# A change to a kernel

A Trainium2 kernel in Tile for eight cores. Each change is traced through the code before it is run; then its result is given, and at the end why.

## The inputs

From the reference program:

~~~python
D_MODEL = 1024
BATCH = 1
SEQ = 1024
DEPTH = 1
N_META = 16
GLA_WIDTH = D_MODEL // 2
GLA_HEADS = 4
GLA_DV = GLA_WIDTH // GLA_HEADS
GLA_DK = GLA_DV // 2
GLA_QK = GLA_HEADS * GLA_DK
GATE_RANK = 16
GATE_NORM = 16.0
CHUNK = 64
SUB = 16
CONV_CH = D_MODEL - GLA_WIDTH
CONV_K = 3
D_FF = 4 * D_MODEL
EPS = 1e-6
PROJ_SIZES = (GLA_QK, GLA_QK, GLA_WIDTH, GLA_WIDTH, GATE_RANK, CONV_CH, CONV_CH, CONV_CH)
PROJ_WIDTH = 2 * GLA_QK + 2 * GLA_WIDTH + GATE_RANK + 3 * CONV_CH
kernel_name = "hymba_gla_shortconv_block"
_first_inputs = setup_float32
_narrow_inputs = setup_float32
_drawn_inputs = setup_float32
def setup_float32(seed: int = 0) -> dict:
    key = jax.random.key(0)
    ks = jax.random.split(key, 14)
    n = jax.random.normal
    return {
        'x': n(ks[0], (BATCH, SEQ, D_MODEL), jnp.float32),
        'meta_tokens': n(ks[1], (N_META, D_MODEL), jnp.float32),
        'norm_mix_w': 1.0 + 0.01 * n(ks[2], (DEPTH, D_MODEL), jnp.float32),
        'w_in': n(ks[3], (DEPTH, D_MODEL, PROJ_WIDTH), jnp.float32) * D_MODEL ** -0.5,
        'w_gate_up': n(ks[4], (DEPTH, GATE_RANK, GLA_QK), jnp.float32) * GATE_RANK ** -0.5,
        'b_gate': 0.1 * n(ks[5], (DEPTH, GLA_QK), jnp.float32),
        'gla_norm_w': 1.0 + 0.01 * n(ks[6], (DEPTH, GLA_DV), jnp.float32),
        'conv_w': n(ks[7], (DEPTH, CONV_K, CONV_CH), jnp.float32) * CONV_K ** -0.5,
        'w_out': n(ks[8], (DEPTH, D_MODEL, D_MODEL), jnp.float32) * D_MODEL ** -0.5,
        'norm_mlp_w': 1.0 + 0.01 * n(ks[9], (DEPTH, D_MODEL), jnp.float32),
        'w_up': n(ks[10], (DEPTH, D_MODEL, D_FF), jnp.float32) * D_MODEL ** -0.5,
        'w_down': n(ks[11], (DEPTH, D_FF, D_MODEL), jnp.float32) * D_FF ** -0.5,
        'norm_final_w': 1.0 + 0.01 * n(ks[12], (D_MODEL,), jnp.float32),
    }
def setup_float32(seed=0):
    import zlib
    import numpy as np
    out = dict(_first_inputs(seed))
    spreads = {}
    factors = {'norm_mix_w': 4.48,
     'b_gate': 3.429,
     'gla_norm_w': 8.0,
     'norm_mlp_w': 7.164,
     'norm_final_w': 5.758}
    for name, (base, spread) in spreads.items():
        noise = np.random.default_rng([zlib.crc32(name.encode()), seed]).standard_normal(out[name].shape)
        drawn = base * np.exp(spread * noise) if base else spread * noise
        out[name] = jnp.asarray(drawn.astype(out[name].dtype))
    for name, factor in factors.items():
        out[name] = (out[name] * factor).astype(out[name].dtype)
    return out
def setup_float32(seed=0):
    out = dict(_narrow_inputs(seed))
    wider = {'norm_mix_w': 3.26, 'gla_norm_w': 12.0, 'norm_mlp_w': 7.97, 'norm_final_w': 6.48}
    for name, times in wider.items():
        mean = out[name].mean()
        out[name] = (mean + times * (out[name] - mean)).astype(out[name].dtype)
    return out
def setup_float32(seed=0):
    import zlib
    import numpy as np
    out = dict(_drawn_inputs(seed))
    spreads = {}
    factors = {}
    for name, (base, spread) in spreads.items():
        noise = np.random.default_rng([zlib.crc32(name.encode()), seed]).standard_normal(out[name].shape)
        drawn = base * np.exp(spread * noise) if base else spread * noise
        out[name] = jnp.asarray(drawn.astype(out[name].dtype))
    for name, factor in factors.items():
        out[name] = (out[name] * factor).astype(out[name].dtype)
    return out
def setup_inputs():
    return {k: jnp.asarray(v).astype(jnp.bfloat16) for k, v in setup_float32(0).items()}
~~~

## The kernel

This version passes the check below. Lines that stand in the diff are not repeated here, as marked.

~~~python
import ml_dtypes
import numpy as np
from concourse import bass, mybir
from concourse.libnrt import PhysicalAddress, get_dma_mask_from_physical, logical_to_physical_core_id
BF = mybir.dt.bfloat16
F32 = mybir.dt.float32
ALU = mybir.AluOpType
ACT = mybir.ActivationFunctionType
POOL = mybir.EngineType.Pool
# ... lines 10 to 16 stand in the diff
    for s in LEVELS:
        i = np.array([n * 2 * s + s + r for n in range(64 // (2 * s)) for r in range(s)])[None, :]
        cols.append((i // (2 * s) == j // (2 * s)) & ((j // s) % 2 == 0))
    cols.append(np.arange(64)[None, :] == j)
    m = np.concatenate(cols, axis=1).astype(np.float32)
    return np.concatenate([m, m], axis=0)
def _engines(mask, n, skip=0):
    es = [e for e in range(16) if mask >> e & 1][skip:skip + n]
    assert len(es) == n
    return sum(1 << e for e in es)
class Arm:
    def __init__(self, arm):
        self.rank = arm.logical % 8
        self.base = arm.logical - self.rank
        self.me = arm.pa.phys
    def to(self, rank, n=16, skip=0):
        ph = logical_to_physical_core_id(self.base + rank, 0, trn_type="TRN2")
        pa = PhysicalAddress.from_phys(ph)
        m = get_dma_mask_from_physical(self.me, ph)
        n = min(n, bin(m).count("1"))
        return n, dict(pid=pa.pnc, routing_id=pa.rid, dma_engine_mask=_engines(m, n, skip))
def kernel(tc, ins, outs):
    nc = tc.nc
    out = outs[0]
    PE, DVE, SC, GP, SP = nc.tensor, nc.vector, nc.scalar, nc.gpsimd, nc.sync
    ET = mybir.EngineType
    consts = np.concatenate([np.eye(128, dtype=np.float32), _masks()], axis=1)
    const_d = nc.inline_tensor(consts.astype(ml_dtypes.bfloat16), name="kconst")
# ... lines 45 to 53 stand in the diff
    peer_off = DVE.snap(128 - vj * 128)
    own_t = nc.s_assert_within(vj, 0, 1)
    peer_t = nc.s_assert_within(DVE.snap(1 - vj), 0, 1)
    x = ins["x"]
    w_in = ins["w_in"][0].rearrange("(k p) c -> p k c", p=128)
    w_up = ins["w_up"][0].rearrange("(k p) c -> p k c", p=128)
    w_out = ins["w_out"][0]
    w_down = ins["w_down"][0].rearrange("(i k p) c -> i p k c", p=128, k=4)
    import contextlib
    with contextlib.ExitStack() as es:
        pool = es.enter_context(tc.sbuf_pool(name="sbuf", bufs=1))
        rpool = es.enter_context(tc.sbuf_pool(name="rp", bufs=3))
        psum = es.enter_context(tc.psum_pool(name="ps", bufs=1))
        def sb(shape, dt, name, tag=None):
            return pool.tile(shape, dt, name=name, tag=tag or name)
# ... lines 69 to 84 stand in the diff
            for arm in tc.SwitchCoreId([POOL], n=128):
                a = Arm(arm)
                n, kw = a.to(a.rank ^ 1, 16)
                cc.remote_dma(dst, src, remote_sem=sem, **kw)
# ... lines 89 to 104 stand in the diff
        groups = {"gr": win_gr[:]}
        for nm, (b, o, _, w) in place.items():
# ... lines 107 to 140 stand in the diff
        ones_t = sb([128, 128], BF, "ones")
# ... lines 142 to 178 stand in the diff
            for k in range(8):
                PE.transpose(tpv[:, k, 0:n], hn[0:n, k * 128:(k + 1) * 128], ident[0:n, 0:n])
            for k in range(5, 8):
# ... lines 182 to 195 stand in the diff
            m = 16 if name == "gr" else 128
            for k in range(8):
# ... lines 198 to 237 stand in the diff
        kdm = sb([128, 16], BF, "kdm")
        DVE.tensor_mul(kd[:], ko, XE[:, 0, :])
        DVE.scalar_tensor_tensor(kdm[:], kT[:, 0:16], flag[:], de[:, 0:16], ALU.mult, ALU.mult)
# ... lines 241 to 275 stand in the diff
            PE.transpose(tp[:, t * 128:(t + 1) * 128], kd[:, t * 128:(t + 1) * 128], ident)
# ... lines 277 to 301 stand in the diff
            a = Arm(arm)
            s = a.rank >> 1
            cross = 0
            for s2 in range(s + 1, 4):
                same = (s2 >> 1) == (s >> 1)
                _, kw = a.to(2 * s2 + (a.rank & 1), 4, 0 if same else (0 if cross % 2 else 4))
                if not same:
                    cross += 1
                cc.remote_dma(sr[:, s, :], st[:], remote_sem=s_state, **kw)
            cc.wait_inc(s_state, 4 * s if s else 0, acquire=[sr[:]]) if s else None
        GP.memset(wup[0][0:1, 0, 0:1], 0.0)
        for h in range(2):
# ... lines 314 to 320 stand in the diff
        for l, s in enumerate(LEVELS):
            nb = 256 // (2 * s)
            ref = Bo.rearrange("p (n q) -> p n q", q=2 * s)[:, :, s - 1:s].unsqueeze(1).to_broadcast([128, 2, nb, s])
            DVE.tensor_tensor(Dl[:, l, :, :].rearrange("p h (n s) -> p h n s", s=s),
                              Bo.rearrange("p (n h s) -> p h n s", h=2, s=s), ref, ALU.subtract)
        SC.activation(El[:, :, 0, :], Dl[:, :, 0, :], ACT.Exp, scale=-1.0 / 16)
        SC.activation(El[:, :, 1, :], Dl[:, :, 1, :], ACT.Exp, scale=1.0 / 16)
        ql = sb([128, 6, 128], BF, "ql")
        qin0 = sb([128, 256], BF, "qin0")
        DVE.tensor_mul(qin0[:], qo[:], XE[:, 1, :])
        for l, s in enumerate(LEVELS):
            half = lambda ap, f: ap.rearrange("p (n f s) -> p n f s", f=2, s=s)[:, :, f, :]
            ns = lambda ap: ap.rearrange("p (n s) -> p n s", s=s)
            DVE.tensor_mul(half(kl[:, l, :], 0), half(ko, 0), ns(El[:, l, 0, :]))
            DVE.tensor_mul(ns(ql[:, l, :]), half(qo[:], 1), ns(El[:, l, 1, :]))
# ... lines 336 to 444 stand in the diff
        for i in range(4):
# ... lines 446 to 460 stand in the diff
        for gq in range(1, 4):
            for ft in range(4):
                ps = mm_ps()
# ... lines 464 to 517 stand in the diff
~~~

## The check

Each version is built for the chip and then run in the instruction-level simulator with its race detector on. The run must end, and the outputs must be finite and agree with the reference within bounds. A version can fail by a data race, a semaphore race, a deadlock, NaN or inf, wrong values, a read of memory that it has not written, or a refusal by the build. The simulator fills memory that was never written with NaN and refuses most reads of bytes that still belong to an earlier tile. Tile gives a tile its slot at its first write; tiles of one tag take their slots in the order in which the code first writes them, while other ready work may be reordered; a deadlock over slots is found when the kernel is built.

## Change 1, to the kernel above

~~~diff
--- before.py
+++ after.py
@@ -10,7 +10,14 @@
 EPS = 1e-6
 LEVELS = (32, 16, 8, 4, 2, 1)
 def input_shard_spec():
-    return {"w_up": (None, None, "hbm"), "w_down": (None, "hbm", None)}
+    return {
+        "x": (None, ("core_a", "core_b"), None),
+        "w_gate_up": (None, None, "hbm"),
+        "b_gate": (None, "hbm"),
+        "conv_w": (None, None, "hbm"),
+        "w_up": (None, None, "hbm"),
+        "w_down": (None, "hbm", None),
+    }
 def _masks():
     j = np.arange(64)[:, None]
     cols = []
@@ -45,9 +52,6 @@
     flag_np = np.zeros((8, 128, 1), np.float32)
     flag_np[0:2] = 1.0
     flag_d = nc.inline_tensor(flag_np, name="kflag")
-    spid = SP.partition_id()
-    sj = SP.snap(spid & 1)
-    ss_ = nc.s_assert_within(SP.snap(spid >> 1), 0, 3)
     vpid = DVE.partition_id()
     vj = DVE.snap(vpid & 1)
     own_off = DVE.snap(vj * 128)
@@ -69,16 +73,26 @@
         def mm_ps():
             return psum.tile([128, 512], F32, name="mm", tag="mm", bufs=3)
         sr = sb([128, 3, 132], F32, "sr")
+        hrec = sb([128, 2, 2], BF, "hrec")
         yown = sb([128, 8, 128], BF, "yown")
         hT2 = sb([128, 2, 8, 128], BF, "hT2")
-        prec = sb([128, 1024], F32, "prec")
-        g = sb([128, 8, 1024], BF, "g")
+        prec = [sb([128, 1024], F32, f"prec{t}") for t in range(2)]
+        g0 = sb([128, 3, 1024], BF, "g0")
+        g1 = sb([128, 4, 1024], BF, "g1")
+        xt = [sb([128, 1024], BF, f"xt{t}") for t in range(2)]
+        xe = sb([16, 1024], BF, "xe")
+        cst = sb([128, 128 + 256], BF, "cst")
+        crow = sb([8, 128], BF, "crow")
+        win_gr = sb([128, 8, 16], BF, "win_gr")
         DVE.memset(sr[:], 0.0)
         DVE.memset(sr[:, :, 128:129], 1.0)
+        DVE.memset(hrec[:], 0.0)
+        for t in range(2):
+            GP.memset(prec[t][:], 0.0)
         cc = es.enter_context(tc.collective(
             replica_groups=[list(range(8))],
-            shared_outs=[sr[:], yown[:], hT2[:], prec[:], g[:]], sems=6))
-        s_state, s_yc, s_yg, s_h, s_p, s_out = cc.sems
+            shared_outs=[sr[:], hrec[:], yown[:], hT2[:], prec[0][:], prec[1][:], g0[:], g1[:]], sems=11))
+        s_state, s_halo, s_yc, s_yg, s_h, s_p0, s_p1a, s_p1b, s_p1c, s_o0, s_o1 = cc.sems
         es.enter_context(tc.manual_schedule(engines={ET.SP, ET.PE, ET.Pool}))
         def pair_send(dst, src, sem, after=None):
             n = 16
@@ -89,16 +103,11 @@
             if after is not None:
                 GP.memset(after, 0.0)
             cc.wait_inc(sem, n, acquire=[dst])
-        cst = sb([128, 128 + 256], BF, "cst")
         flag = sb([128, 1], F32, "flag")
-        xt = [sb([128, 1024], BF, f"xt{t}") for t in range(2)]
-        xe = sb([18, 1024], BF, "xe")
         xo = sb([128, 1024], BF, "xo")
-        crow = sb([8, 128], BF, "crow")
         crow2 = sb([16, 128], BF, "crow2")
         wgu = sb([16, 128], BF, "wgu")
         wfb = sb([128, 1024], BF, "wfb")
-        win_gr = sb([128, 8, 16], BF, "win_gr")
         wbig = [sb([128, 8, 512], BF, f"win{i}", f"w8{i}") for i in range(3)]
         place = {"k": (0, 0, 256, 128), "q": (0, 128, 0, 128), "v": (0, 256, 512, 256), "cc": (1, 0, 2064, 256),
                  "cx": (1, 256, 2576, 256), "cb": (2, 0, 1552, 256), "g": (2, 256, 1024, 256)}
@@ -107,34 +116,30 @@
             groups[nm] = wbig[b][:, :, o:o + w]
         wout = [sb([128, 4, 1024], BF, f"wout{i}") for i in range(2)]
         wup = [sb([128, 8, 512], BF, f"wup{i}") for i in range(4)]
+        for t in range(2):
+            SP.dma_start(out=xt[t][:], in_=x[0, t * 128:(t + 1) * 128, :])
         SC.dma_start(out=cst[:], in_=const_d[:])
         SC.dma_start(out=crow[:], in_=ins["norm_mix_w"][0].rearrange("(k p) -> k p", p=128))
         SC.dma_start(out=win_gr[:], in_=w_in[:, :, 1536:1552])
-        GP.dma_start(out=xe[0:16, :], in_=ins["meta_tokens"][:, :])
+        SC.preload_act_table_set("natural_log_exp_and_others")
+        GP.dma_start(out=xe[:], in_=ins["meta_tokens"][:, :])
+        GP.dma_start(out=wgu[:], in_=ins["w_gate_up"][0, :, :])
+        GP.dma_start(out=crow2[9:10, :], in_=ins["b_gate"][:, :])
         GP.dma_start(out=crow2[0:8, :], in_=ins["norm_mlp_w"][0].rearrange("(k p) -> k p", p=128))
         GP.dma_start(out=crow2[8:9, :], in_=ins["gla_norm_w"][:, :])
-        tok0 = SP.snap(ss_ * 256)
-        halo0 = nc.s_assert_within(SP.snap((tok0 + 1022) & 1023), 0, 1022)
-        for t in range(2):
-            SP.dma_start(out=xt[t][:], in_=x[0, bass.ds(tok0 + t * 128, 128), :])
-        SP.dma_start(out=xe[16:18, :], in_=x[0, bass.ds(halo0, 2), :], cond=(spid > 1))
-        SP.dma_start(out=xe[16:18, :], in_=ins["meta_tokens"][14:16, :], cond=(spid < 2))
-        SP.dma_start(out=crow2[9:10, :], in_=ins["b_gate"][:, bass.ds(sj * 128, 128)])
-        SP.dma_start(out=wgu[:], in_=ins["w_gate_up"][0, :, bass.ds(sj * 128, 128)])
-        for k in range(3):
-            SP.dma_start(out=crow2[10 + 2 * k:12 + 2 * k, :],
-                         in_=ins["conv_w"][0, k, bass.ds(sj * 256, 256)].rearrange("(c p) -> c p", p=128))
+        GP.dma_start(out=crow2[10:16, :], in_=ins["conv_w"][0].rearrange("k (c p) -> (k c) p", p=128))
+        spid = SP.partition_id()
+        sj = SP.snap(spid & 1)
         for nm in ("k", "v", "q", "cc", "cx", "cb", "g"):
             _, _, start, w = place[nm]
             SP.dma_start(out=groups[nm], in_=w_in[:, :, bass.ds(sj * w + start, w)])
             if nm == "v":
                 SP.dma_start(out=flag[:], in_=flag_d[bass.ds(spid, 1), :, :].rearrange("o p f -> (o p) f"))
-        SP.dma_start(out=xo[:], in_=x[0, bass.ds(spid * 128, 128), :])
+        SP.dma_start(out=xo[:], in_=x[0, bass.ds(sj * 128, 128), :])
         for i, base in enumerate((512, 512, 0, 0)):
             off = (sj * 256 + base) if i % 2 == 0 else (base + 256 - sj * 256)
             SP.dma_start(out=wout[i // 2][:, 2 * (i % 2):2 * (i % 2) + 2, :],
                          in_=w_out[bass.ds(off, 256), :].rearrange("(k p) c -> p k c", p=128))
-        SC.preload_act_table_set("natural_log_exp_and_others")
         ident = cst[:, 0:128]
         mask_l = cst[:, 128:320].rearrange("p (l i) -> p l i", l=6)
         mask_d = cst[:, 320:384]
@@ -142,37 +147,38 @@
         DVE.memset(ones_t[:], 1.0 / 128)
         zero_t = sb([128, 512], BF, "zero")
         DVE.memset(zero_t[:], 0.0)
-        onesr = sb([128, 274], F32, "onesr")
+        onesr = sb([128, 272], F32, "onesr")
         DVE.memset(onesr[:], 1.0)
         eps = sb([128, 1], F32, "eps")
         DVE.memset(eps[:], EPS)
+        c80 = sb([128, 1], F32, "c80")
+        DVE.memset(c80[:], 80.0)
         kl = sb([128, 6, 256], BF, "kl")
         GP.memset(kl[:], 0.0)
         Hbz = sb([128, 2, 4, 128], BF, "Hbz")
         GP.memset(Hbz[:], 0.0)
         qin1 = sb([128, 2, 256], BF, "qin1")
         GP.memset(qin1[:], 0.0)
-        xT = sb([128, 8, 274], BF, "xT")
+        xT = sb([128, 8, 272], BF, "xT")
         junk = sb([128, 1024], BF, "junk")
-        junk2 = sb([128, 1024], BF, "junk2", "sg")
+        junk2 = sb([128, 512], BF, "junk2")
         col = sb([128, 8], F32, "col")
         col2 = sb([128, 16], F32, "col2")
-        cps = psum.tile([128, 1024], BF, name="cps", tag="O", bufs=1)
+        cps = psum.tile([128, 1024], BF, name="cps", tag="O0", bufs=1)
         PE.transpose(cps[:, 0:8], crow[:], ident[0:8, 0:8])
         DVE.tensor_copy(col[:], cps[:, 0:8])
-        def inv_pow(dst, src, power, n=128):
-            SC.activation(dst, src, ACT.Ln, bias=eps[0:n])
+        def inv_pow(dst, src, power, n=128, bias=None):
+            SC.activation(dst, src, ACT.Ln, bias=eps[0:n] if bias is None else bias)
             SC.activation(dst, dst, ACT.Exp, scale=-power)
         def norm_tile(src, n, off, idx, tag):
-            ssq = sb([128, 1], F32, f"ssq{idx}")
+            ssq = sb([128, 2], F32, f"ssq{idx}")
             rs = sb([128, 1], F32, f"rs{idx}")
-            hn = sb([128, 1024], BF, f"hn{idx}", f"hn{idx % 2}")
-            if idx == 1:
-                DVE.scalar_tensor_tensor(junk2[0:n, :], src[:], 1.0 / 1024, src[:], ALU.mult, ALU.mult,
-                                         accum_out=ssq[0:n])
-            else:
-                SC.activation(junk[0:n, :], src[:], ACT.Square, scale=1.0 / 32, accum_out=ssq[0:n])
-            inv_pow(rs[0:n], ssq[0:n], 0.5, n)
+            hn = sb([128, 1024], BF, f"hn{idx}")
+            SC.activation(junk[0:n, 0:512], src[:, 0:512], ACT.Square, scale=1.0 / 32, accum_out=ssq[0:n, 0:1])
+            DVE.scalar_tensor_tensor(junk2[0:n, :], src[:, 512:1024], 1.0 / 1024, src[:, 512:1024], ALU.mult, ALU.mult,
+                                     accum_out=ssq[0:n, 1:2])
+            DVE.tensor_scalar(ssq[0:n, 1:2], ssq[0:n, 1:2], EPS, None, ALU.add)
+            inv_pow(rs[0:n], ssq[0:n, 0:1], 0.5, n, bias=ssq[0:n, 1:2])
             DVE.tensor_scalar(hn[0:n, :], src[:], rs[0:n], None, ALU.mult)
             tp = psum.tile([128, 1024], BF, name="tpx", tag=tag, bufs=1)
             tpv = tp[:].rearrange("p (k t) -> p k t", k=8)
@@ -182,14 +188,14 @@
                 SC.activation(xT[:, k, off:off + n], tpv[:, k, 0:n], ACT.Copy, scale=col[:, k:k + 1])
             DVE.tensor_tensor(xT[:, 0:5, off:off + n], tpv[:, 0:5, 0:n],
                               col[:, 0:5].unsqueeze(2).to_broadcast([128, 5, n]), ALU.mult)
-        norm_tile(xt[0], 128, 18, 0, "tp")
-        norm_tile(xt[1], 128, 146, 1, "S")
-        norm_tile(xe, 18, 0, 2, "tp")
-        cps2 = psum.tile([128, 1024], BF, name="cps2", tag="O", bufs=1)
+        norm_tile(xt[0], 128, 16, 0, "tp")
+        norm_tile(xe, 16, 0, 2, "S1")
+        norm_tile(xt[1], 128, 144, 1, "S0")
+        cps2 = psum.tile([128, 1024], BF, name="cps2", tag="O1", bufs=1)
         PE.transpose(cps2[:, 0:16], crow2[:], ident[0:16, 0:16])
         DVE.tensor_copy(col2[:], cps2[:, 0:16])
         wmlp, gnw, bg = col2[:, 0:8], col2[:, 8:9], col2[:, 9:10]
-        cw = lambda k, ct: col2[:, 10 + 2 * k + ct:11 + 2 * k + ct]
+        dg = sb([128, 6, 128], BF, "dg")
         def proj(name, ct, lo, hi, dst=None):
             w = groups[name]
             ps = mm_ps()[:] if dst is None else dst
@@ -198,40 +204,39 @@
                 PE.matmul(ps[0:m, 0:hi - lo], lhsT=w[:, k, ct * 128:ct * 128 + m], rhs=xT[:, k, lo:hi],
                           start=(k == 0), stop=(k == 7))
             return ps
-        ps = proj("gr", 0, 0, 274)
-        grT = sb([16, 274], BF, "grT")
-        DVE.tensor_copy(grT[:], ps[0:16, 0:274])
-        ps = proj("k", 0, 0, 274)
-        kT = sb([128, 274], BF, "kT")
-        SC.activation(kT[:], ps[:, 0:274], ACT.Copy)
-        ko = kT[:, 18:274]
+        ps = proj("gr", 0, 0, 272)
+        grT = sb([16, 272], BF, "grT")
+        SC.activation(grT[:], ps[0:16, 0:272], ACT.Copy)
+        ps = proj("k", 0, 0, 272)
+        kT = sb([128, 272], BF, "kT")
+        SC.activation(kT[:], ps[:, 0:272], ACT.Copy)
+        ko = kT[:, 16:272]
         zps = mm_ps()
-        PE.matmul(zps[:, 0:274], lhsT=wgu[:], rhs=grT[:], start=True, stop=True)
-        za = sb([128, 274], F32, "za")
-        zm = sb([128, 274], F32, "zm")
-        SC.activation(za[:], zps[:, 0:274], ACT.Abs, bias=bg)
-        DVE.tensor_scalar(zm[:], zps[:, 0:274], bg, 0.0, ALU.add, ALU.min)
+        PE.matmul(zps[:, 0:272], lhsT=wgu[:], rhs=grT[:], start=True, stop=True)
+        za = sb([128, 272], F32, "za")
+        zm = sb([128, 272], F32, "zm")
+        SC.activation(za[:], zps[:, 0:272], ACT.Abs, bias=bg)
+        DVE.tensor_scalar(zm[:], zps[:, 0:272], bg, 0.0, ALU.add, ALU.min)
         SC.activation(za[:], za[:], ACT.Exp, scale=-1.0)
         SC.activation(za[:], za[:], ACT.Ln, bias=1.0)
-        gk = sb([128, 274], F32, "gk")
+        gk = sb([128, 272], F32, "gk")
         DVE.tensor_sub(gk[:], zm[:], za[:])
-        DVE.memset(gk[:, 16:18], 0.0)
-        B = sb([128, 274], F32, "B")
+        B = sb([128, 272], F32, "B")
         DVE.tensor_tensor_scan(B[:], onesr[:], gk[:], 0.0, ALU.mult, ALU.add)
-        Bo = B[:, 18:274]
+        Bo = B[:, 16:272]
         XD = sb([128, 3, 256], F32, "XD")
         XE = sb([128, 3, 256], BF, "XE")
         c4 = lambda ap: ap.rearrange("p (c i) -> p c i", c=4)
         Bend = c4(Bo)[:, :, 63:64]
         Bst = sb([128, 4], F32, "Bst")
         DVE.tensor_tensor(c4(XD[:, 0, :]), Bend.to_broadcast([128, 4, 64]), c4(Bo), ALU.subtract)
-        DVE.tensor_copy(Bst[:, 0:1], B[:, 17:18])
+        DVE.tensor_copy(Bst[:, 0:1], B[:, 15:16])
         DVE.tensor_copy(Bst[:, 1:4], c4(Bo)[:, 0:3, 63])
         dm = sb([128, 24], F32, "dm")
         de = sb([128, 24], F32, "de")
-        DVE.tensor_scalar(dm[:, 0:16], B[:, 0:16], -1.0, B[:, 17:18], ALU.mult, ALU.add)
+        DVE.tensor_scalar(dm[:, 0:16], B[:, 0:16], -1.0, B[:, 15:16], ALU.mult, ALU.add)
         DVE.tensor_tensor(dm[:, 16:20], c4(Bo)[:, :, 63], Bst[:], ALU.subtract)
-        DVE.tensor_tensor(dm[:, 20:21], Bo[:, 255:256], B[:, 17:18], ALU.subtract)
+        DVE.tensor_tensor(dm[:, 20:21], Bo[:, 255:256], B[:, 15:16], ALU.subtract)
         SC.activation(XE[:, 0, :], XD[:, 0, :], ACT.Exp, scale=1.0 / 16)
         SC.activation(de[:, 0:21], dm[:, 0:21], ACT.Exp, scale=1.0 / 16)
         kd = sb([128, 256], BF, "kd")
@@ -241,35 +246,27 @@
         vs = sb([128, 2, 256], BF, "vs")
         vm = sb([16, 256], BF, "vm")
         for t in range(3):
-            n, off = (128, 18 + 128 * t) if t < 2 else (16, 0)
+            n, off = (128, 16 + 128 * t) if t < 2 else (16, 0)
             ps = mm_ps()
             for k in range(8):
                 PE.matmul(ps[0:n, 0:256], lhsT=xT[:, k, off:off + n], rhs=groups["v"][:, k, :],
                           start=(k == 0), stop=(k == 7))
             SC.activation(vs[:, t, :] if t < 2 else vm[:], ps[0:n, 0:256], ACT.Copy)
-        ps = proj("q", 0, 18, 274)
+        ps = proj("q", 0, 16, 272)
         qo = sb([128, 256], BF, "qo")
         SC.activation(qo[:], ps[:, 0:256], ACT.Copy, scale=0.125)
         ysc = sb([128, 2, 128], BF, "ysc")
         ysg = sb([128, 2, 128], BF, "ysg")
+        uu = sb([128, 2, 258], BF, "uu")
+        uh = sb([128, 2, 2], BF, "uh")
         def conv_cc(ct):
-            ps = proj("cc", ct, 0, 274)
+            ps = proj("cc", ct, 0, 272)
             ccs = sb([128, 258], BF, f"ccs{ct}")
-            SC.activation(ccs[:], ps[:, 16:274], ACT.Copy)
+            SC.activation(ccs[:], ps[:, 14:272], ACT.Copy)
             return ccs
         def conv_cx(ct, ccs):
-            ps = proj("cx", ct, 0, 274)
-            u = sb([128, 258], F32, f"u{ct}")
-            DVE.tensor_mul(u[:], ccs[:], ps[:, 16:274])
-            t0 = sb([128, 256], F32, f"t0{ct}")
-            SC.activation(t0[:], u[:, 2:258], ACT.Copy, scale=cw(2, ct))
-            DVE.scalar_tensor_tensor(t0[:], u[:, 1:257], cw(1, ct), t0[:], ALU.mult, ALU.add)
-            DVE.scalar_tensor_tensor(t0[:], u[:, 0:256], cw(0, ct), t0[:], ALU.mult, ALU.add)
-            return t0
-        def conv_cb(ct, t0):
-            ps = proj("cb", ct, 18, 274)
-            DVE.tensor_mul(ysc[:, ct, :], t0[:, bass.ds(peer_off, 128)], ps[:, bass.ds(peer_off, 128)])
-            DVE.tensor_mul(yown[:, ct, :], t0[:, bass.ds(own_off, 128)], ps[:, bass.ds(own_off, 128)])
+            ps = proj("cx", ct, 0, 272)
+            DVE.tensor_mul(uu[:, ct, :], ccs[:], ps[:, 14:272])
         ccs0 = conv_cc(0)
         tp = psum.tile([128, 1024], BF, name="tpk", tag="tp", bufs=1)
         for t in range(2):
@@ -277,25 +274,25 @@
         PE.transpose(tp[0:16, 256:384], kdm[:], ident)
         kTs = sb([128, 2, 128], BF, "kTs")
         kTmeta = sb([16, 128], BF, "kTmeta")
-        DVE.tensor_copy(kTs[:].rearrange("p t d -> p (t d)"), tp[:, 0:256])
-        DVE.tensor_copy(kTmeta[:], tp[0:16, 256:384])
-        kv = psum.tile([128, 2, 512], F32, name="kv", tag="S", bufs=1)
+        SC.activation(kTs[:].rearrange("p t d -> p (t d)"), tp[:, 0:256], ACT.Copy)
+        SC.activation(kTmeta[:], tp[0:16, 256:384], ACT.Copy)
+        kv = [psum.tile([128, 512], F32, name=f"kv{i}", tag=f"S{i}", bufs=1) for i in range(2)]
         for h in range(2):
             hs = slice(h * 64, h * 64 + 64)
             vh = slice(h * 128, h * 128 + 128)
-            PE.matmul(kv[hs, 0, 256:384], lhsT=kTmeta[:, hs], rhs=vm[:, vh], start=True, stop=True)
+            PE.matmul(kv[0][hs, 256:384], lhsT=kTmeta[:, hs], rhs=vm[:, vh], start=True, stop=True)
             for c in range(4):
                 par, t = c % 2, c // 2
                 pr = slice(par * 64, par * 64 + 64)
-                PE.matmul(kv[hs, par, t * 128:t * 128 + 128], lhsT=kTs[pr, t, hs], rhs=vs[pr, t, vh],
+                PE.matmul(kv[par][hs, t * 128:t * 128 + 128], lhsT=kTs[pr, t, hs], rhs=vs[pr, t, vh],
                           start=True, stop=True)
         H = sb([128, 4, 128], F32, "H")
         st = sb([128, 132], F32, "st")
         DVE.memset(st[:, 129:132], 0.0)
-        DVE.tensor_copy(H[:, 0, :], kv[:, 0, 256:384])
+        SC.activation(H[:, 0, :], kv[0][:, 256:384], ACT.Copy)
         for c in range(4):
             dst = H[:, c + 1, :] if c < 3 else st[:, 0:128]
-            DVE.scalar_tensor_tensor(dst, H[:, c, :], de[:, 16 + c:17 + c], kv[:, c % 2, (c // 2) * 128:(c // 2) * 128 + 128],
+            DVE.scalar_tensor_tensor(dst, H[:, c, :], de[:, 16 + c:17 + c], kv[c % 2][:, (c // 2) * 128:(c // 2) * 128 + 128],
                                      ALU.mult, ALU.add)
         DVE.tensor_copy(st[:, 128:129], de[:, 20:21])
         for arm in tc.SwitchCoreId([POOL], n=128):
@@ -314,7 +311,7 @@
             hs = slice(h * 64, h * 64 + 64)
             SC.activation(Hbz[hs, h, :, :], H[hs, :, :], ACT.Copy)
         DVE.tensor_tensor(c4(XD[:, 1, :]), c4(Bo), Bst[:].unsqueeze(2).to_broadcast([128, 4, 64]), ALU.subtract)
-        DVE.tensor_scalar(XD[:, 2, :], Bo, B[:, 17:18], None, ALU.subtract)
+        DVE.tensor_scalar(XD[:, 2, :], Bo, B[:, 15:16], None, ALU.subtract)
         SC.activation(XE[:, 1:3, :], XD[:, 1:3, :], ACT.Exp, scale=1.0 / 16)
         Dl = sb([128, 6, 2, 128], F32, "Dl", "big1")
         El = sb([128, 6, 2, 128], BF, "El")
@@ -336,109 +333,129 @@
         for h in range(2):
             hs = slice(h * 64, h * 64 + 64)
             DVE.tensor_mul(qin1[hs, h, :], qo[hs, :], XE[hs, 2, :])
-        t00 = conv_cx(0, ccs0)
-        conv_cb(0, t00)
+        for i in range(6):
+            DVE.tensor_scalar(dg[:, i, :], ident, col2[:, 10 + i:11 + i], None, ALU.mult)
         ccs1 = conv_cc(1)
-        t01 = conv_cx(1, ccs1)
-        conv_cb(1, t01)
-        pair_send(yown[:, 2:4, :], ysc[:], s_yc, after=wup[1][0:1, 0, 0:1])
-        gps = mm_ps()
-        for h in range(2):
-            proj("g", h, 18, 274, dst=gps[:, h * 256:(h + 1) * 256])
-        gm = sb([128, 512], F32, "gm")
-        sg = sb([128, 512], F32, "sg", "sg")
-        DVE.tensor_scalar(gm[:], gps[:], -80.0, None, ALU.max)
-        SC.activation(gm[:], gm[:], ACT.Exp, scale=-1.0)
-        SC.activation(gm[:], gm[:], ACT.Ln, bias=1.0)
-        SC.activation(gm[:], gm[:], ACT.Exp, scale=-1.0)
-        DVE.scalar_tensor_tensor(sg[:], gps[:], gnw, gm[:], ALU.mult, ALU.mult)
+        conv_cx(0, ccs0)
+        conv_cx(1, ccs1)
+        DVE.tensor_copy(uh[:], uu[:, :, 256:258])
+        for arm in tc.SwitchCoreId([POOL], n=128):
+            a = Arm(arm)
+            if a.rank < 6:
+                _, kw = a.to(a.rank + 2, 2)
+                cc.remote_dma(hrec[:], uh[:], remote_sem=s_halo, **kw)
+            if a.rank > 1:
+                cc.wait_inc(s_halo, 2, acquire=[hrec[:]])
+        DVE.scalar_tensor_tensor(uu[:, :, 0:2], uu[:, :, 0:2], flag[:], hrec[:], ALU.mult, ALU.add)
         A = sb([128, 2, 6, 2, 32], BF, "A")
         Ad = sb([128, 2, 2, 64], BF, "Ad")
-        S = psum.tile([128, 2, 512], F32, name="S", tag="S", bufs=1)
-        Sl = S[:, :, 0:384].rearrange("p h (l t i) -> p h l t i", l=6, t=2)
-        Sd = S[:, :, 384:512].rearrange("p h (t i) -> p h t i", t=2)
+        S = [psum.tile([128, 512], F32, name=f"S{i}", tag=f"S{i}", bufs=1) for i in range(2)]
+        Sl = [t_[:, 0:384].rearrange("p (l t i) -> p l t i", l=6, t=2) for t_ in S]
+        Sd = [t_[:, 384:512].rearrange("p (t i) -> p t i", t=2) for t_ in S]
         for h in range(2):
             hs = slice(h * 64, h * 64 + 64)
             for c in range(4):
                 par, t = c % 2, c // 2
                 pr = slice(par * 64, par * 64 + 64)
                 cs = slice(c * 64, c * 64 + 64)
-                PE.matmul(Sd[pr, h, t, :], lhsT=kT[hs, 18 + c * 64:82 + c * 64], rhs=qo[hs, cs], start=True, stop=True)
+                PE.matmul(Sd[h][pr, t, :], lhsT=kT[hs, 16 + c * 64:80 + c * 64], rhs=qo[hs, cs], start=True, stop=True)
                 for l in range(6):
-                    PE.matmul(Sl[pr, h, l, t, :], lhsT=kl[hs, l, cs], rhs=ql[hs, l, c * 32:c * 32 + 32],
+                    PE.matmul(Sl[h][pr, l, t, :], lhsT=kl[hs, l, cs], rhs=ql[hs, l, c * 32:c * 32 + 32],
                               start=True, stop=True)
-        O = psum.tile([128, 2, 512], F32, name="O", tag="O", bufs=1)
-        Ov = O[:, :, 0:256].rearrange("p a (h t i) -> p a h t i", h=2, t=2)
+            DVE.tensor_tensor(A[:, h], Sl[h], mask_l.unsqueeze(2).to_broadcast([128, 6, 2, 32]), ALU.mult)
+            DVE.tensor_tensor(Ad[:, h], Sd[h], mask_d.unsqueeze(1).to_broadcast([128, 2, 64]), ALU.mult)
+        cbp = mm_ps()
+        for ct in range(2):
+            proj("cb", ct, 16, 272, dst=cbp[:, ct * 256:(ct + 1) * 256])
+        cbs = sb([128, 2, 256], BF, "cbs")
+        SC.activation(cbs[:].rearrange("p c t -> p (c t)"), cbp[:], ACT.Copy)
+        cvp = mm_ps()
+        cv = cvp[:].rearrange("p (c t) -> p c t", c=2)
+        for ct in range(2):
+            for k in range(3):
+                PE.matmul(cv[:, ct, :], lhsT=dg[:, 2 * k + ct, :], rhs=uu[:, ct, k:k + 256], start=(k == 0), stop=(k == 2))
+        DVE.tensor_mul(ysc[:], cv[:, :, bass.ds(peer_off, 128)], cbs[:, :, bass.ds(peer_off, 128)])
+        DVE.tensor_mul(yown[:, 0:2, :], cv[:, :, bass.ds(own_off, 128)], cbs[:, :, bass.ds(own_off, 128)])
+        pair_send(yown[:, 2:4, :], ysc[:], s_yc, after=wup[1][0:1, 0, 0:1])
+        O = [psum.tile([128, 512], F32, name=f"O{i}", tag=f"O{i}", bufs=1) for i in range(2)]
+        Ov = [t_[:, 0:256].rearrange("p (h t i) -> p h t i", h=2, t=2) for t_ in O]
         for par in range(2):
-            PE.matmul(O[:, par, 0:256], lhsT=zero_t[:, 0:128], rhs=zero_t[:, 0:256], start=True, stop=False,
+            PE.matmul(O[par][:, 0:256], lhsT=zero_t[:, 0:128], rhs=zero_t[:, 0:256], start=True, stop=False,
                       skip_group_check=True)
         def omm(o, lhsT, rhs, stop=False):
             PE.matmul(o, lhsT=lhsT, rhs=rhs, start=False, stop=stop, skip_group_check=True)
         for h in range(2):
             for c in range(4):
-                omm(Ov[:, c % 2, h, c // 2, :], Hbz[:, h, c, :], qin0[:, c * 64:c * 64 + 64])
-        for h in range(2):
-            DVE.tensor_tensor(A[:, h], Sl[:, h], mask_l.unsqueeze(2).to_broadcast([128, 6, 2, 32]), ALU.mult)
-            DVE.tensor_tensor(Ad[:, h], Sd[:, h], mask_d.unsqueeze(1).to_broadcast([128, 2, 64]), ALU.mult)
+                omm(Ov[c % 2][:, h, c // 2, :], Hbz[:, h, c, :], qin0[:, c * 64:c * 64 + 64])
         for h in range(2):
             for c in range(4):
                 par, t = c % 2, c // 2
                 pr = slice(par * 64, par * 64 + 64)
                 v = vs[pr, t, h * 128:(h + 1) * 128]
-                omm(Ov[:, par, h, t, :], v, Ad[pr, h, t, :])
+                omm(Ov[par][:, h, t, :], v, Ad[pr, h, t, :])
                 for l, s in enumerate(LEVELS):
-                    omm(Ov[:, par, h, t, :].rearrange("p (n f s) -> p n f s", f=2, s=s)[:, :, 1, :], v,
+                    omm(Ov[par][:, h, t, :].rearrange("p (n f s) -> p n f s", f=2, s=s)[:, :, 1, :], v,
                         A[pr, h, l, t, :].rearrange("p (n s) -> p n s", s=s))
-        MX = psum.tile([128, 2, 512], F32, name="MX", tag="S", bufs=1)
-        mx = MX[:].rearrange("p a b -> p (a b)")
-        for b in range(2):
-            PE.matmul(mx[:, b * 512:(b + 1) * 512], lhsT=zero_t[:, 0:128], rhs=zero_t[:], start=True, stop=False,
-                      skip_group_check=True)
-        for m in range(8):
-            PE.matmul(mx[:, m * 128:(m + 1) * 128], lhsT=xo[:, m * 128:(m + 1) * 128], rhs=ident,
-                      start=False, stop=False, skip_group_check=True)
-        def out_proj(ks):
-            for m in range(8):
-                for k in ks:
-                    PE.matmul(mx[:, m * 128:(m + 1) * 128], lhsT=wout[k // 4][:, k % 4, m * 128:(m + 1) * 128],
-                              rhs=yown[:, k, :], start=False, stop=(k == 7), skip_group_check=True)
         P1 = sb([128, 128], F32, "P1")
         Pb = sb([128, 128], BF, "Pb")
         DVE.scalar_tensor_tensor(P1[:], sr[:, 0, 0:128], sr[:, 1, 128:129], sr[:, 1, 0:128], ALU.mult, ALU.add)
         DVE.scalar_tensor_tensor(Pb[:], P1[:], sr[:, 2, 128:129], sr[:, 2, 0:128], ALU.mult, ALU.add)
         for h in range(2):
             for par in range(2):
-                omm(Ov[:, par, h, :, :], Pb[:], qin1[:, h, :].rearrange("p (t a i) -> p a t i", t=2, a=2)[:, par],
+                omm(Ov[par][:, h, :, :], Pb[:], qin1[:, h, :].rearrange("p (t a i) -> p a t i", t=2, a=2)[:, par],
                     stop=(h == 1))
-        out_proj((0, 1))
         sq = sb([128, 2, 256], BF, "sq")
-        SC.activation(sq[:], O[:, :, 0:256], ACT.Square)
+        for par in range(2):
+            SC.activation(sq[:, par, :], O[par][:, 0:256], ACT.Square)
+        gps = mm_ps()
+        for h in range(2):
+            proj("g", h, 16, 272, dst=gps[:, h * 256:(h + 1) * 256])
+        gm = sb([128, 512], F32, "gm")
+        sg = sb([128, 512], F32, "sg")
+        SC.activation(gm[:], gps[:], ACT.Relu, bias=c80[:])
+        SC.activation(gm[:], gm[:], ACT.Exp, scale=-1.0, bias=c80[:])
+        SC.activation(gm[:], gm[:], ACT.Ln, bias=1.0)
+        SC.activation(gm[:], gm[:], ACT.Exp, scale=-1.0)
+        DVE.scalar_tensor_tensor(sg[:], gps[:], gnw, gm[:], ALU.mult, ALU.mult)
         ms = mm_ps()
         PE.matmul(ms[:], lhsT=ones_t[:], rhs=sq[:].rearrange("p h t -> p (h t)"), start=True, stop=True)
+        MX = [psum.tile([128, 512], F32, name=f"MX{i}", tag=f"S{i}", bufs=1) for i in range(2)]
+        mx = lambda m: MX[m // 4][:, (m % 4) * 128:(m % 4) * 128 + 128]
+        for b in range(2):
+            PE.matmul(MX[b][:], lhsT=zero_t[:, 0:128], rhs=zero_t[:], start=True, stop=False, skip_group_check=True)
+        for m in range(8):
+            PE.matmul(mx(m), lhsT=xo[:, m * 128:(m + 1) * 128], rhs=ident, start=False, stop=False,
+                      skip_group_check=True)
+        def out_proj(ks):
+            for m in range(8):
+                for k in ks:
+                    PE.matmul(mx(m), lhsT=wout[k // 4][:, k % 4, m * 128:(m + 1) * 128],
+                              rhs=yown[:, k, :], start=False, stop=(k == 7), skip_group_check=True)
+        out_proj((0, 1))
         out_proj((2, 3))
-        rg = sb([128, 512], F32, "rg", "hn0")
-        inv_pow(rg[:], ms[:], 0.5)
-        rgv = rg[:].rearrange("p (a h t i) -> p a h t i", a=2, h=2, t=2)
+        rg = sb([128, 2, 256], F32, "rg")
+        so = sb([128, 2, 256], F32, "so")
+        inv_pow(rg[:].rearrange("p a t -> p (a t)"), ms[:], 0.5)
         sgv = sg[:].rearrange("p (h t a i) -> p a h t i", h=2, t=2, a=2)
-        for a_ in range(2):
-            DVE.tensor_mul(rgv[:, a_], rgv[:, a_], sgv[:, a_])
-        for h in range(2):
-            DVE.tensor_mul(ysg[:, h, :].rearrange("p (a i) -> p a i", a=2), rgv[:, :, h, bass.ds(peer_t, 1), :].rearrange("p a o i -> p (a o) i"),
-                           Ov[:, :, h, bass.ds(peer_t, 1), :].rearrange("p a o i -> p (a o) i"))
-        for h in range(2):
-            DVE.tensor_mul(yown[:, 4 + h, :].rearrange("p (a i) -> p a i", a=2), rgv[:, :, h, bass.ds(own_t, 1), :].rearrange("p a o i -> p (a o) i"),
-                           Ov[:, :, h, bass.ds(own_t, 1), :].rearrange("p a o i -> p (a o) i"))
+        for par in range(2):
+            DVE.tensor_mul(so[:, par, :].rearrange("p (h t i) -> p h t i", h=2, t=2), sgv[:, par], Ov[par])
+        pick = lambda tile, t: tile[:].rearrange("p a (h t i) -> p h t a i", h=2, t=2)[:, :, bass.ds(t, 1)].rearrange(
+            "p h o a i -> p (h o) a i")
+        y4 = lambda ap: ap.rearrange("p h (a i) -> p h a i", a=2)
+        DVE.tensor_mul(y4(ysg[:]), pick(rg, peer_t), pick(so, peer_t))
+        DVE.tensor_mul(y4(yown[:, 4:6, :]), pick(rg, own_t), pick(so, own_t))
         pair_send(yown[:, 6:8, :], ysg[:], s_yg, after=wup[2][0:1, 0, 0:1])
         out_proj((4, 5))
         out_proj((6, 7))
         mT = sb([128, 8, 128], BF, "mT")
-        mx8 = mx.rearrange("p (k t) -> p k t", k=8)
-        DVE.tensor_tensor(hT2[:, 0, 0:4, :], mx8[:, 0:4, :], wmlp[:, 0:4].unsqueeze(2).to_broadcast([128, 4, 128]), ALU.mult)
-        for m in range(4, 8):
-            SC.activation(hT2[:, 0, m, :], mx8[:, m, :], ACT.Copy, scale=wmlp[:, m:m + 1])
+        m4 = lambda b: MX[b][:].rearrange("p (k t) -> p k t", k=4)
+        DVE.tensor_tensor(hT2[:, 0, 0:4, :], m4(0), wmlp[:, 0:4].unsqueeze(2).to_broadcast([128, 4, 128]), ALU.mult)
+        for m in (4, 5):
+            SC.activation(hT2[:, 0, m, :], mx(m), ACT.Copy, scale=wmlp[:, m:m + 1])
+        DVE.tensor_tensor(hT2[:, 0, 6:8, :], m4(1)[:, 2:4, :], wmlp[:, 6:8].unsqueeze(2).to_broadcast([128, 2, 128]), ALU.mult)
         pair_send(hT2[:, 1, :, :], hT2[:, 0, :, :], s_h, after=wup[3][0:1, 0, 0:1])
-        DVE.tensor_copy(mT[:, 0:4, :], mx8[:, 0:4, :])
-        SC.activation(mT[:, 4:8, :], mx8[:, 4:8, :], ACT.Copy)
+        DVE.tensor_copy(mT[:, 0:4, :], m4(0))
+        SC.activation(mT[:, 4:8, :], m4(1), ACT.Copy)
         for i in range(4):
             SP.dma_start(out=wup[i][:], in_=w_up[:, :, i * 512:(i + 1) * 512])
         wdn = [sb([128, 4, 1024], BF, f"wdn{i}", f"w8{i}" if i < 3 else None) for i in range(4)]
@@ -446,15 +463,16 @@
             SP.dma_start(out=wdn[i][:], in_=w_down[i])
         SP.dma_start(out=wfb[:], in_=ins["norm_final_w"][:].partition_broadcast(128))
         U = sb([128, 2, 16, 128], BF, "U")
-        for ft in range(4):
-            for sl in range(2):
-                ps = mm_ps()
+        tiles = (own_t, peer_t)
+        for sl in range(2):
+            ps = mm_ps()
+            for ft in range(4):
                 for k in range(8):
-                    PE.matmul(ps[:, 0:128], lhsT=wup[0][:, k, ft * 128:(ft + 1) * 128], rhs=hT2[:, sl, k, :],
+                    PE.matmul(ps[:, ft * 128:(ft + 1) * 128], lhsT=wup[0][:, k, ft * 128:(ft + 1) * 128], rhs=hT2[:, sl, k, :],
                               start=(k == 0), stop=(k == 7))
-                r = rpool.tile([128, 256], F32, name="relu")
-                SC.activation(r[:, 0:128], ps[:, 0:128], ACT.Relu)
-                DVE.tensor_mul(U[:, sl, ft, :], r[:, 0:128], r[:, 0:128])
+            r = rpool.tile([128, 512], F32, name="relu")
+            SC.activation(r[:], ps[:], ACT.Relu)
+            DVE.tensor_mul(U[:, bass.ds(tiles[sl], 1), 0:4, :].rearrange("p o f t -> p (o f t)"), r[:], r[:])
         tp = psum.tile([128, 1024], BF, name="tph", tag="tp", bufs=1)
         for k in range(8):
             PE.transpose(tp[:, k * 128:(k + 1) * 128], mT[:, k, :], ident)
@@ -464,54 +482,72 @@
                 for k in range(8):
                     PE.matmul(ps[:, 0:256].rearrange("p (a b) -> p a b", a=2), lhsT=wup[gq][:, k, ft * 128:(ft + 1) * 128],
                               rhs=hT2[:, :, k, :], start=(k == 0), stop=(k == 7))
-                r = rpool.tile([128, 256], F32, name="relu")
-                SC.activation(r[:], ps[:, 0:256], ACT.Relu)
-                rv = r[:].rearrange("p (a b) -> p a b", a=2)
-                DVE.tensor_mul(U[:, :, 4 * gq + ft, :], rv, rv)
+                r = rpool.tile([128, 512], F32, name="relu")
+                SC.activation(r[:, 0:256], ps[:, 0:256], ACT.Relu)
+                for sl in range(2):
+                    rv = r[:, sl * 128:(sl + 1) * 128]
+                    DVE.tensor_mul(U[:, bass.ds(tiles[sl], 1), 4 * gq + ft, :].rearrange("p o t -> p (o t)"), rv, rv)
         h = sb([128, 1024], F32, "h", "big1")
         DVE.tensor_copy(h[:], tp[:])
         ssh = sb([128, 1], F32, "ssh")
         r2 = sb([128, 1], F32, "r2")
         SC.activation(junk[:], h[:], ACT.Square, scale=1.0 / 32, accum_out=ssh[:])
         inv_pow(r2[:], ssh[:], 1.0)
-        DP = psum.tile([128, 2, 512], F32, name="DP", tag="O", bufs=1)
         psnd = sb([128, 1024], F32, "psnd")
-        for n in range(2):
-            for f in range(16):
-                PE.matmul(DP[:, n, :], lhsT=U[:, 1, f, :], rhs=wdn[f // 4][:, f % 4, n * 512:(n + 1) * 512],
-                          start=(f == 0), stop=(f == 15))
-            if n == 0:
-                SC.activation(psnd[:, 0:512], DP[:, 0, :], ACT.Copy)
+        h2 = sb([128, 1024], F32, "h2")
+        y = [sb([128, 1024], BF, f"y{t}") for t in range(2)]
+        plans = (
+            (((0, 512), (512, 512)), ((0, 1024, s_p0),)),
+            (((0, 512), (512, 384), (896, 128)), ((0, 512, s_p1a), (512, 384, s_p1b), (896, 128, s_p1c))),
+        )
+        def part_send(t, lo, w, sem):
+            ns = slice(lo, lo + w)
+            for arm in tc.SwitchCoreId([POOL], n=128):
+                a = Arm(arm)
+                if a.rank & 1 != t:
+                    _, kw = a.to(a.rank ^ 1, 16)
+                    cc.remote_dma(prec[t][:, ns], psnd[:, ns], remote_sem=sem, **kw)
+                else:
+                    cc.wait_inc(sem, 16, acquire=[prec[t][:, ns]])
+        for t in range(2):
+            sfs = sb([128, 4], F32, f"sfs{t}")
+            pre = sb([128, 1024], F32, "pre")
+            blocks, sends = plans[t]
+            done = 0
+            for bi, (lo, w) in enumerate(blocks):
+                ns = slice(lo, lo + w)
+                dn = mm_ps()[:, 0:w]
+                for f in range(16):
+                    PE.matmul(dn, lhsT=U[:, t, f, :], rhs=wdn[f // 4][:, f % 4, ns], start=(f == 0), stop=(f == 15))
+                SC.activation(psnd[:, ns], dn, ACT.Copy)
+                DVE.scalar_tensor_tensor(pre[:, ns], dn, r2[:], h[:, ns], ALU.mult, ALU.add)
+                for slo, sw, sem in sends:
+                    if slo + sw == lo + w:
+                        part_send(t, slo, sw, sem)
+            for bi, (lo, w) in enumerate(blocks):
+                ns = slice(lo, lo + w)
+                DVE.scalar_tensor_tensor(h2[:, ns], prec[t][:, ns], r2[:], pre[:, ns], ALU.mult, ALU.add)
+                SC.activation(junk[:, ns], h2[:, ns], ACT.Square, scale=1.0 / 32, accum_out=sfs[:, bi:bi + 1])
+                DVE.tensor_mul(h2[:, ns], h2[:, ns], wfb[:, ns])
+            rf = sb([128, 1], F32, f"rf{t}")
+            n = len(blocks)
+            DVE.tensor_scalar(sfs[:, 3:4], sfs[:, 0:1], EPS, None, ALU.add)
+            if n == 3:
+                DVE.tensor_add(sfs[:, 3:4], sfs[:, 3:4], sfs[:, 1:2])
+            inv_pow(rf[:], sfs[:, n - 1:n], 0.5, bias=sfs[:, 3:4])
+            SC.activation(y[t][:, 0:448], h2[:, 0:448], ACT.Copy, scale=rf[:])
+            DVE.tensor_scalar(y[t][:, 448:1024], h2[:, 448:1024], rf[:], None, ALU.mult)
+            gt, sem = ((g0, s_o0), (g1, s_o1))[t]
+            for arm in tc.SwitchCoreId([POOL], n=128):
+                a = Arm(arm)
+                if a.rank == 0:
+                    cc.wait_inc(sem, 8 * (3 + t), acquire=[gt[:]])
+                elif a.rank & 1 == t:
+                    _, kw = a.to(0, 8)
+                    cc.remote_dma(gt[:, a.rank // 2 - (1 - t), :], y[t][:], remote_sem=sem, **kw)
+            o8 = out[0].rearrange("(r s p) f -> s p r f", p=128, s=2)
+            if t == 0:
+                SP.dma_start(out=o8[0][:, 0, :], in_=y[0][:], cond=(spid < 1), cond_hint=False)
+                SP.dma_start(out=o8[0][:, 1:4, :], in_=g0[:], cond=(spid < 1), cond_hint=False)
             else:
-                DVE.tensor_copy(psnd[:, 512:1024], DP[:, 1, :])
-        pair_send(prec[:], psnd[:], s_p)
-        DVE.scalar_tensor_tensor(h[:], prec[:], r2[:], h[:], ALU.mult, ALU.add)
-        DN = psum.tile([128, 2, 512], F32, name="DN", tag="S", bufs=1)
-        h2 = sb([128, 1024], F32, "h2")
-        blocks = ((0, 512), (512, 256), (768, 256))
-        sfs = sb([128, 4], F32, "sfs")
-        for bi, (lo, w) in enumerate(blocks):
-            dn = DN[:, lo // 512, lo % 512:lo % 512 + w]
-            for f in range(16):
-                PE.matmul(dn, lhsT=U[:, 0, f, :], rhs=wdn[f // 4][:, f % 4, lo:lo + w], start=(f == 0), stop=(f == 15))
-            ns = slice(lo, lo + w)
-            DVE.scalar_tensor_tensor(h2[:, ns], dn, r2[:], h[:, ns], ALU.mult, ALU.add)
-            SC.activation(junk[:, ns], h2[:, ns], ACT.Square, scale=1.0 / 32, accum_out=sfs[:, bi:bi + 1])
-            DVE.tensor_mul(h2[:, ns], h2[:, ns], wfb[:, ns])
-        rf = sb([128, 1], F32, "rf")
-        DVE.tensor_add(sfs[:, 0:1], sfs[:, 0:1], sfs[:, 1:2])
-        DVE.tensor_add(sfs[:, 0:1], sfs[:, 0:1], sfs[:, 2:3])
-        inv_pow(rf[:], sfs[:, 0:1], 0.5)
-        y = sb([128, 1024], BF, "y")
-        SC.activation(y[:, 0:448], h2[:, 0:448], ACT.Copy, scale=rf[:])
-        DVE.tensor_scalar(y[:, 448:1024], h2[:, 448:1024], rf[:], None, ALU.mult)
-        for arm in tc.SwitchCoreId([POOL], n=128):
-            a = Arm(arm)
-            if a.rank:
-                n, kw = a.to(0, 8)
-                cc.remote_dma(g[:, a.rank, :], y[:], remote_sem=s_out, **kw)
-            else:
-                cc.wait_inc(s_out, 56, acquire=[g[:]])
-        o8 = out[0].rearrange("(r p) f -> p r f", p=128)
-        SC.dma_start(out=o8[:, 0, :], in_=y[:], cond=(SC.partition_id() < 1), cond_hint=False)
-        SP.dma_start(out=o8[:, 1:8, :], in_=g[:, 1:8, :], cond=(spid < 1), cond_hint=False)
+                SP.dma_start(out=o8[1], in_=g1[:], cond=(spid < 1), cond_hint=False)
~~~

### Trace

1. The diff in order:
- Shard spec: x, w_gate_up, b_gate and conv_w become per-core shards.
- `spid`/`sj` move below the first loads.
- New or split tiles `hrec`, `prec[0..1]`, `g0`, `g1`; 11 semaphores instead of 6.
- Loads: the halo rows of `xe` go; `crow2` and `wgu` come from GP; `xo` is indexed by `sj`.
- Token width goes 274 to 272; `junk2` is halved, `c80` is new, the `hn` tiles are separate; tags S and O split into S0, S1, O0, O1.
- norm, decay and kv are re-indexed; some copies move to SC.
- Conv uses `uu`, a halo exchange and diagonal matmuls `dg`.
- S, O, MX are per bank; the gate uses Relu; `so` and `pick` are new.
- U is indexed by absolute tile; down projection runs per tile with split sends, two gathers and three output DMAs.

2. Shards. w_gate_up columns 256/2=128 fit `wgu[16,128]`; b_gate is [1,128] into row 9; conv_w [3,256] as `(k c) p` gives 6 rows into 10:16, row 10+2k+c. `dg[:, 2 * k + ct]` reads `col2[:, 10 + i]`, the same index. x holds 256 rows per stage if the two axes name the stage, which matches the rank pairing `rank >> 1`; the mesh lines are not printed. `xo` takes rows sj*128, the own tile. Consistent.

3. Columns. Meta tokens sit at 0..15, tile 0 at 16..143, tile 1 at 144..271. `Bo = B[:, 16:272]`, the state base is `B[:, 15:16]`, S uses kT 16+64c to 80+64c, c=3 ending at 272. The removed `gk[:, 16:18]` memset belonged to the removed halo columns. Right.

4. Does the norm still sum the row? SC squares columns 0:512 into `ssq[..0:1]`, DVE sums 512:1024 into `1:2`, EPS is added, and Ln gets input `0:1` with bias `1:2`. Both columns are written first. Fine.

5. Halo. `uu` holds ps columns 14:272, 258 wide; index 0,1 are the last meta tokens, 256,257 the last own tokens. `uh` copies the latter before the send. Rank r<6 sends to r+2 on 2 engines; rank>1 waits 2 on `s_halo`, one sender each, so no other increment can meet it. Ranks 0,1 keep the `hrec` memset of 0 and flag 1; the others have flag 0, so uu*0+hrec. The receiver sends before it waits, and its send does not use `hrec`: no ring. `cv` k=0,1,2 reads `uu[k:k+256]`, the causal taps.

6. PSUM banks: mm 3, tp 1, S0, S1, O0, O1 one each: 8 in all. kv[par] takes row tile par (meta K=16 starts at partition 0, bank 0); S[h] takes row tile h; O[par] takes v from rows par. Each 64-row tile keeps its own bank, so the case that the PSUM page of the Trainium skill warns of, different row tiles accessing the same PSUM bank at the same time, does not arise. DVE reading S[0] while PE writes S[1] touches another bank.

7. Does a second `start=True` in one bank lose sums? `cbp`, `cvp`, `gps` and the first U tile hold consecutive groups; each ends before the next starts. The Trainium skill's PSUM page says first_mm clears bits, not data, so finished columns stay. Closed.

8. mm slots on PE's written order: cc1, cx0, cx1, cbp, cvp, gps, ms. cbp needs an earlier slot, freed by a copy; cvp needs cx0, freed by the `uu` multiply; gps needs cx1; ms needs cbp, freed by `cbs`. None of these frees depends on a later PE instruction. cv waits for the halo, which the neighbour sends without waiting on this core.

9. Gate: Relu(g+80), then exp(-(that)+80) = exp(-max(g,-80)), at most exp(80), about 5.5e34, finite; Ln(1+·), Exp(-·) give the sigmoid. `c80` is memset earlier. `so[par] = sgv[:, par]*Ov[par]` in (h t i) order; rg carries the same order from `sq`. `pick` takes tile t and leaves h, a, i, matching `y4`. One PSUM input per DVE instruction.

10. U: sl=0 is own, stored at `own_t`; sl=1 at `peer_t`; together they cover both tiles, so no byte of U is unwritten when read. hT2[:,0] is covered: 0:4 DVE, 4 and 5 SC, 6:8 DVE. SC and DVE share bank MX[1] there; Tile orders same-bank accesses of two engines.

11. Down projection, t=0: blocks (0,512), (512,512); the send fires at 1024. Odd ranks send 16 engines on `s_p0`; even ranks wait 16. t=1: the ends 512, 896, 1024 fire `s_p1a`, `s_p1b`, `s_p1c`, one semaphore per slice, so the completions cannot mix. The core not owning t reads `prec[t]`, which GP memset to 0: finite, and its y is unused. sfs: t=0 Ln(s1 + (s0+EPS)); t=1 adds s1 to column 3 and uses s2. Right.

12. Is `psnd` rewritten at t=1 while an odd rank's t=0 send still reads it? `remote_dma(prec[t][:, ns], psnd[:, ns])` names the source as an operand of a Tile-traced instruction, and the t=1 `SC.activation(psnd[:, ns], ...)` writes it, so a WAR edge follows if the source is tracked to its completion. The Trainium skill does not say how this call tracks it; no printed line shows it missing. It stays the weakest place. `pre` and `h2` are reused by local engines only, with ordinary edges.

13. Pool order. Rank 0: waits s_p0, then 24 on s_o0 (ranks 2, 4, 6 at 8), then sends t=1 slices to rank 1, then waits 32 on s_o1 (1, 3, 5, 7). Ranks 2, 4, 6 need only their odd peers' t=0 sends, made before anything of t=1. Odd ranks do nothing at the t=0 gather. No cycle. Indices: g0 ranks 2, 4, 6 give 0, 1, 2; g1 ranks 1..7 give 0..3. Output row r*256+s*128+p agrees: y[0] to r=0, g0 to 1:4, g1 to all of s=1.

14. Space grows by a few tiles of 1 to 4 KiB, and about 2 KiB comes off the gather buffer; no limit is in sight. wdn still reuses the w8 slots after the later g projection has read them; PE reaches that without needing wdn.

15. Nothing certain was found. The riskiest new access is the second write of `psnd` against the t=0 remote read; the operand edge from `remote_dma(... psnd[:, ns] ...)` closes it. If that edge lacked completion, a data race would be met. The forecast is a pass.

Verdict before the run: it passes the check (chance of passing: 77 in 100).

### Result

The version was refused by the build.

~~~text
ValueError: Not enough space for pool "sbuf" with 213.6875 kb per partition, max_allocated=0 in MemoryType.SB. There was 207.8740234375 kb per partition left
Pool allocated at kernel.py:85
~~~

## Trying a fix

Pool "sbuf" asks for 213.6875 kb per partition, and 207.874 kb is left. Rounding each tag to 32 bytes, the printed tiles give exactly 213.6875. Before the change they gave 199.3125. The growth comes mainly from the second `prec`, `pre`, the second `y`, separate tags for the three `hn` tiles and `rg`, `so`, `dg`, `uu`, `cbs` and `junk2`. Pool "rp" has 3 slots of [128, 512] F32, another 6 kb, likely drawn from the same space, so about 11.82 kb must go. Disjoint lifetimes supply it. `U` is first written after `out_proj` has finished with `wout[0]`: 8 kb. `pre` comes after the last read of `xT`: 4 kb. `h2` comes long after `El`: 3 kb. All these predecessors have their last use earlier in the code, and none of the six is a shared output.

~~~diff
--- before.py
+++ after.py
@@ -463,5 +463,5 @@
             SP.dma_start(out=wdn[i][:], in_=w_down[i])
         SP.dma_start(out=wfb[:], in_=ins["norm_final_w"][:].partition_broadcast(128))
-        U = sb([128, 2, 16, 128], BF, "U")
+        U = sb([128, 2, 16, 128], BF, "U", "wout0")
         tiles = (own_t, peer_t)
         for sl in range(2):
@@ -495,5 +495,5 @@
         inv_pow(r2[:], ssh[:], 1.0)
         psnd = sb([128, 1024], F32, "psnd")
-        h2 = sb([128, 1024], F32, "h2")
+        h2 = sb([128, 1024], F32, "h2", "El")
         y = [sb([128, 1024], BF, f"y{t}") for t in range(2)]
         plans = (
@@ -512,5 +512,5 @@
         for t in range(2):
             sfs = sb([128, 4], F32, f"sfs{t}")
-            pre = sb([128, 1024], F32, "pre")
+            pre = sb([128, 1024], F32, "pre", "xT")
             blocks, sends = plans[t]
             done = 0
~~~

The pool drops by 8 + 4 + 3 = 15 kb to 198.6875 kb, and with 6 kb for "rp" the total is 204.6875 kb, about 3.2 kb under the limit. Each new tile follows its slot's predecessor in code order, so no slot deadlock is expected, and each is written before it is read. The main risk is a fault in the new exchanges that the refused allocation hid from the simulator. Chance of passing: 77 in 100.

The patched version passed the check.

The run confirms that with the three shared tags both pools fit and every check passes; the patched version was not run on a chip. No run tested each tag alone. The "about 11.82 kb" is 11.81. The patch cures the fault. It gives up no overlap: data already orders `U`, `pre` and `h2` after the last reads of `wout[0]`, `xT` and `El`. The printed code shows no other place that must be mended.

## Why change 1 failed

The deciding rule is the build's own: a pool takes its full size when the kernel is built. With `bufs=1` every distinct tag adds its largest tile, however short that tile's life. Code order alone lets no two tags share bytes.

Before the change, sharing kept the sum down: `rg` lay on `hn0` with two of the `hn` tiles, `junk2` lay on `sg`, and there was one `prec` and one `y`. That left room for the three smaller `relu` buffers too.

On a chip. The build refuses this version, so no program exists and nothing reaches a chip.

The trace in hindsight. Step 14 went wrong: "Space grows by a few tiles of 1 to 4 KiB, and about 2 KiB comes off the gather buffer; no limit is in sight." It assumed small growth and formed no sum. The 2 KiB saving is right, but the net growth of `sbuf`, with that saving counted, is about 14.4 KiB. The step also missed that `relu` grows from 1024 to 2048 bytes in `rp`, which with three buffers is 3 KiB more.

The shapes needed for the sum are printed: `wbig`, `wout`, `wup` and `wdn3` alone take 80 KiB, `g0` and `g1` 14, `U` 8, the two `prec` tiles 8 together. The Trainium skill's SBUF page gives about 208 KiB usable, so the overflow was visible before the build.

Steps 5 and 13 order sends and `cc.wait_inc` as if Pool executed the waits. By default the call executes nothing and holds no engine; later accesses of the `acquire=` buffers wait. Step 12's doubt about `psnd`, which step 15 repeats as the riskiest access, is not the reported fault: the patched version still rewrites `psnd` at `t=1` and passes.

To carry over. When a change splits or enlarges tiles, adds copies or takes tiles off shared tags, add the largest tile of every tag in bytes, rounded as the allocator pads it and multiplied by its `bufs`, over all pools that are open together, and compare the sum with the roughly 208 KiB that the Trainium skill gives.
